# A change to a kernel

A Trainium2 kernel in Tile. Each change is traced through the code before it is run; then its result is given, and at the end why.

## The inputs

From the reference program:

~~~python
D_MODEL = 1024
BATCH = 1
SEQ = 512
DEPTH = 2
N_MIXERS = 2
N_CONV_LAYERS = (DEPTH + 1) // 2
N_MLA_LAYERS = DEPTH // 2
N_DENSE_LAYERS = (DEPTH + 1) // 2
N_MOE_LAYERS = DEPTH // 2
CONV_WIDTH = 3
N_HEADS = 8
QK_NOPE_DIM = 128
QK_ROPE_DIM = 64
QK_HEAD_DIM = QK_NOPE_DIM + QK_ROPE_DIM
V_HEAD_DIM = 128
Q_LORA_RANK = 384
KV_LORA_RANK = 256
ROPE_THETA = 10000.0
Q_BLOCK = 128
D_FF_DENSE = 2816
N_EXPERTS = 8
TOP_K = 2
D_FF_EXPERT = 2048
EPS = 1e-6
kernel_name = "hybrid_shortconv_mla_moe_trunk"
_drawn_inputs = setup_inputs
def setup_inputs(seed: int = 0) -> dict:
    key = jax.random.key(seed)
    ks = jax.random.split(key, 24)
    f32 = jnp.float32
    res_scale = (2 * DEPTH) ** -0.5
    def w(k, shape, fan_in, extra=1.0):
        return jax.random.normal(k, shape, f32) * (fan_in ** -0.5) * extra
    def gain(k, shape):
        return 1.0 + 0.02 * jax.random.normal(k, shape, f32)
    x = jax.random.normal(ks[0], (BATCH, SEQ, D_MODEL), f32)
    start = jax.random.randint(ks[1], (BATCH, 1), 0, 4096, dtype=jnp.int32)
    positions = (start + jnp.arange(SEQ, dtype=jnp.int32)[None, :]).astype(jnp.int32)
    return {
        "x": x,
        "positions": positions,
        "norm_mix": gain(ks[2], (DEPTH, D_MODEL)),
        "norm_ffn": gain(ks[3], (DEPTH, D_MODEL)),
        "conv_w_in": w(ks[4], (N_CONV_LAYERS, D_MODEL, 3 * D_MODEL), D_MODEL),
        "conv_w": w(ks[5], (N_CONV_LAYERS, CONV_WIDTH, D_MODEL), CONV_WIDTH),
        "conv_w_out": w(ks[6], (N_CONV_LAYERS, D_MODEL, D_MODEL), D_MODEL, res_scale),
        "mla_w_down": w(ks[7], (N_MLA_LAYERS, D_MODEL, Q_LORA_RANK + KV_LORA_RANK + QK_ROPE_DIM), D_MODEL),
        "mla_q_a_norm": gain(ks[8], (N_MLA_LAYERS, Q_LORA_RANK)),
        "mla_kv_a_norm": gain(ks[9], (N_MLA_LAYERS, KV_LORA_RANK)),
        "mla_w_uq": w(ks[10], (N_MLA_LAYERS, Q_LORA_RANK, N_HEADS * QK_HEAD_DIM), Q_LORA_RANK),
        "mla_w_ukv": w(ks[11], (N_MLA_LAYERS, KV_LORA_RANK, N_HEADS * (QK_NOPE_DIM + V_HEAD_DIM)), KV_LORA_RANK),
        "mla_q_norm": gain(ks[12], (N_MLA_LAYERS, QK_HEAD_DIM)),
        "mla_k_norm": gain(ks[13], (N_MLA_LAYERS, QK_HEAD_DIM)),
        "mla_w_o": w(ks[14], (N_MLA_LAYERS, N_HEADS * V_HEAD_DIM, D_MODEL), N_HEADS * V_HEAD_DIM, res_scale),
        "ffn_w_gate": w(ks[15], (N_DENSE_LAYERS, D_MODEL, D_FF_DENSE), D_MODEL),
        "ffn_w_up": w(ks[16], (N_DENSE_LAYERS, D_MODEL, D_FF_DENSE), D_MODEL),
        "ffn_w_down": w(ks[17], (N_DENSE_LAYERS, D_FF_DENSE, D_MODEL), D_FF_DENSE, res_scale),
        "moe_router": w(ks[18], (N_MOE_LAYERS, D_MODEL, N_EXPERTS), D_MODEL),
        "moe_w_gate": w(ks[19], (N_MOE_LAYERS, N_EXPERTS, D_MODEL, D_FF_EXPERT), D_MODEL),
        "moe_w_up": w(ks[20], (N_MOE_LAYERS, N_EXPERTS, D_MODEL, D_FF_EXPERT), D_MODEL),
        "moe_w_down": w(ks[21], (N_MOE_LAYERS, N_EXPERTS, D_FF_EXPERT, D_MODEL), D_FF_EXPERT, res_scale),
    }
def setup_inputs(seed=0):
    import zlib
    import numpy as np
    out = dict(_drawn_inputs(seed))
    spreads = {}
    factors = {'norm_ffn': 2.747,
     'mla_q_a_norm': 8.0,
     'mla_kv_a_norm': 7.525,
     'mla_q_norm': 8.0,
     'mla_k_norm': 8.0}
    for name, (base, spread) in spreads.items():
        noise = np.random.default_rng([zlib.crc32(name.encode()), seed]).standard_normal(out[name].shape)
        drawn = base * np.exp(spread * noise) if base else spread * noise
        out[name] = __import__('jax').numpy.asarray(drawn.astype(out[name].dtype))
    for name, factor in factors.items():
        out[name] = (out[name] * factor).astype(out[name].dtype)
    return out
~~~

## The kernel

This version passes the check below. Parts that the changes do not touch are left out, as marked.

~~~python
import math
from contextlib import ExitStack
import concourse.bass as bass
import concourse.tile as tile
from concourse import mybir
from concourse.bass import ds
from concourse._compat import with_exitstack
F32 = mybir.dt.float32
F32R = mybir.dt.float32r
BF16 = mybir.dt.bfloat16
I32 = mybir.dt.int32
AF = mybir.ActivationFunctionType
ALU = mybir.AluOpType
AX = mybir.AxisListType
PSUM = bass.MemoryType.PSUM
DRAM = bass.MemoryType.DRAM
P = 128
T = 512
D = 1024
NB = D // P
TB = T // P
EPS = 1e-6
H = 8
NE = 8
CAP = 152
HC = CAP // 2
# ... lines 27 to 32 stand in the diff
V_QA = 56
V_KVA = 59
V_QN = 61
V_KN = 62
NV = 63
class Stream:
    def __init__(self, nc, raw_pool, pool, chunks, ahead, raws):
        self.nc, self.raw_pool, self.pool, self.chunks = nc, raw_pool, pool, chunks
        self.ahead, self.raws = ahead, raws
        self.limit = self.raw_limit = len(chunks)
        self.n_raw = self.n_split = self.n_lo = 0
        self.raw, self.hi, self.lo = {}, {}, {}
        self.k, self.j, self.manual = -1, TW, False
    def load(self, parts=1):
        src, w, _ = self.chunks[self.n_raw]
        wt = CW if self.chunks[self.n_raw][2] is F32R else w
        t = self.raw_pool.tile([P, wt], F32, name="w_raw", tag="w_raw", bufs=self.raws)
        s = w // parts
        for i in range(parts):
            self.nc.sync.dma_start(t[:, i * s:(i + 1) * s], src[:, i * s:(i + 1) * s])
            if parts > 1:
                yield
        self.raw[self.n_raw] = t
        self.n_raw += 1
    def split_hi(self):
# ... lines 58 to 60 left out
        hi = self.pool.tile([P, wt], F32R, name="w_hi", tag="w_hi", bufs=self.ahead + 1)
        self.nc.scalar.copy(hi[:, :w], self.raw[k][:, :w])
        self.hi[k] = hi
        self.n_split += 1
    def split_lo(self):
# ... lines 66 to 68 left out
        lo = self.pool.tile([P, wt], lo_dt, name="w_lo", tag="w_lo", bufs=self.ahead + 1)
        self.nc.vector.tensor_tensor(lo[:, :w], self.raw.pop(k)[:, :w], self.hi[k][:, :w].bitcast(F32), ALU.subtract)
        self.lo[k] = lo
        self.n_lo += 1
    def split(self, parts=1):
        if parts == 1:
            self.split_hi()
            self.split_lo()
            return
        k = self.n_split
        raw = self.raw.pop(k)
        hi = self.pool.tile([P, CW], F32R, name="w_hi", tag="w_hi", bufs=self.ahead + 1)
        lo = self.pool.tile([P, CW], F32R, name="w_lo", tag="w_lo", bufs=self.ahead + 1)
        n = 2048 // parts
        for i in range(parts):
            s = slice(i * n, (i + 1) * n)
            self.nc.scalar.copy(hi[:, s], raw[:, s])
            self.nc.vector.tensor_tensor(lo[:, s], raw[:, s], hi[:, s].bitcast(F32), ALU.subtract)
        self.hi[k], self.lo[k] = hi, lo
        self.n_split += 1
        self.n_lo += 1
    def chunk(self):
        self.k += 1
        if self.manual:
            return self.hi[self.k], self.lo[self.k]
        while self.n_split < min(self.k + self.ahead + 1, self.limit):
            while self.n_raw < min(self.n_split + self.raws, self.raw_limit):
                list(self.load())
            self.split()
        self.hi.pop(self.k - 1, None)
        self.lo.pop(self.k - 1, None)
        return self.hi[self.k], self.lo[self.k]
# ... lines 101 to 113 left out
def hybrid_trunk_kernel(ctx, tc, xT_in, pos_in, vecs_in, rope_g, invf_in, ident_in, cst_in, info_in, dslot_in, gain_in,
                        tab_init, w_a, w_hp, w_o, router_in, w_moe, out):
    nc = tc.nc
    mm = nc.tensor.matmul
    act = nc.scalar.activation
    tt = nc.vector.tensor_tensor
    ts = nc.vector.tensor_scalar
    stt = nc.vector.scalar_tensor_tensor
    cpool = ctx.enter_context(tc.tile_pool(name="cpool", bufs=1))
    spool = ctx.enter_context(tc.tile_pool(name="spool", bufs=2))
    dram = ctx.enter_context(tc.tile_pool(name="dram", bufs=1, space=DRAM))
    NA = 52
    chunks = [(w_a[i], 2048, F32R) for i in range(NA)]
# ... lines 127 to 130 left out
    n_dense = len(chunks)
    chunks += [(w_moe[i], 2048, BF16) for i in range(NE * 24)]
    xctx, wctx = ExitStack(), ExitStack()
    def right(c, name):
        return c.enter_context(tc.tile_pool(name=name, bufs=1, side="right"))
    xT = right(ctx, "xtpool").tile([P, NB, T], F32, name="xT")
    xpool = right(xctx, "xpool")
    ws = Stream(nc, right(wctx, "rpool"), right(wctx, "wpool"), chunks, 1, 2)
    ws.limit = n_dense
    ws.raw_limit = n_dense
    vec = cpool.tile([P, NV], F32, name="vec")
    nc.gpsimd.dma_start(vec, vecs_in)
    first = ws.load(8)
# ... lines 144 to 147 left out
    ident = cpool.tile([P, P], F32, name="ident")
    nc.gpsimd.dma_start(ident, ident_in)
    ones = cpool.tile([P, P], F32, name="ones")
# ... lines 151 to 161 left out
    rhl = cpool.tile([P, NB, 2 * NE], F32R, name="rhl")
# ... lines 163 to 185 left out
    def rsqrt_s(out_t, m):
        n = 1
        for d in m.shape[1:]:
            n *= d
        h = mhalf[:, 0:n]
        if len(m.shape) == 3:
            h = h.rearrange("p (a b) -> p a b", a=m.shape[1])
        nc.gpsimd.tensor_tensor(out_t, m, h, ALU.pow)
    def col(i):
        return vec[:, i:i + 1]
    def row3(ps, n, xh, xl):
        for kc in range(n):
            wh, wl = ws.block()
            mm(ps, wh, xh[:, kc, :], start=kc == 0, stop=False)
            mm(ps, wh, xl[:, kc, :], start=False, stop=False)
            mm(ps, wl, xh[:, kc, :], start=False, stop=kc == n - 1)
# ... lines 202 to 214 left out
    def sumsq(acc, kb, src, pool):
        if kb == 0:
            act(acc, src, AF.Square)
        else:
            sq = pool.tile([P, T], F32, name="sq", tag="sq")
            act(sq, src, AF.Square)
            tt(acc, acc, sq, ALU.add)
    def split_x(xs, kb, g, pool):
        xh, xl, acc = xs
# ... lines 224 to 226 left out
    def tok_sums(ps, acc):
        for tb in range(TB):
            mm(ps[:, tb:tb + 1], acc[:, tb * P:(tb + 1) * P], ones[:, 0:1], start=True, stop=True)
    with tc.tile_pool(name="dn", bufs=1) as dn, tc.tile_pool(name="dt", bufs=2) as dt, \
            tc.tile_pool(name="dps", bufs=8, space=PSUM) as dps:
        def psum():
            return dps.tile([P, T], F32, name="ps", tag="ps")
# ... lines 234 to 241 left out
        xs = new_xs()
# ... lines 243 to 251 left out
        for i in range(NB):
            pc, pu, pb = psum(), psum(), psum()
# ... lines 254 to 276 left out
        xs = new_xs()
        for fo in range(NB):
            ps = psum()
            row3(ps, NB, gh, gl)
            tt(xT[:, fo, :], ps, xT[:, fo, :], ALU.add)
            split_x(xs, fo, V_FFN0, dt)
        for half in range(2):
            ah = dn.tile([P, 11, T], F32R, name="ah")
            al = dn.tile([P, 11, T], F32R, name="al")
            for f in range(11):
                pg, pu = psum(), psum()
                row3(pg, NB, xs[0], xs[1])
                row3(pu, NB, xs[0], xs[1])
                if half == 0 and f == 0:
                    r = norm_bcast(xs[2])
# ... lines 292 to 296 left out
                tt(u, u, g, ALU.mult)
                nc.scalar.copy(ah[:, f, :], u)
                tt(al[:, f, :], u, ah[:, f, :].bitcast(F32), ALU.subtract)
            if half == 1:
                xs = new_xs()
            for fo in range(NB):
                ps = psum()
                row3(ps, 11, ah, al)
                tt(xT[:, fo, :], ps, xT[:, fo, :], ALU.add)
                if half == 1:
# ... lines 307 to 360 stand in the diff
        act(junk[:, 0:64], kr_t[:, tb, :], AF.Square, accum_out=ssr[:, tb:tb + 1])
    tt(ssr, ssr, r1sq, ALU.mult)
    def rope(dst, src, tb4, nh, which):
        t = [tables[:, which, i, :, None, :].to_broadcast([P, TB, nh, 32]) for i in range(4)]
        a = mt.tile([P, TB, nh, 32], F32, name="ra", tag="ra", bufs=1)
        b = mt.tile([P, TB, nh, 32], F32, name="rb2", tag="rb2", bufs=1)
        x1, x2 = src[:, :, :, 0:32], src[:, :, :, 32:64]
        tt(a, x1, t[0], ALU.mult)
        tt(b, x2, t[1], ALU.mult)
        tt(dst[:, :, :, 0:32], a, b, ALU.subtract)
        a = mt.tile([P, TB, nh, 32], F32, name="ra", tag="ra", bufs=1)
        b = mt.tile([P, TB, nh, 32], F32, name="rb2", tag="rb2", bufs=1)
        tt(a, x2, t[2], ALU.mult)
        tt(b, x1, t[3], ALU.mult)
        tt(dst[:, :, :, 32:64], a, b, ALU.add)
    kr = mp.tile([P, TB, 1, 64], F32, name="kr")
    rope(kr, kr_t[:, :, None, :], TB, 1, 1)
    def bc(ap, shape):
        return ap[:, :, None].to_broadcast(shape)
    def split_ps(hi, lo, ps, g=None):
        if g is None:
            nc.scalar.copy(hi, ps)
            tt(lo, ps, hi.bitcast(F32), ALU.subtract)
# ... lines 384 to 389 stand in the diff
    qk_ar = [quarter(part, 1) for part in "hl"]
    b8 = [P, TB, 2]
# ... lines 392 to 411 stand in the diff
                mm(ps, ch[:, 3 + kc, t_s], wl[:, w_s], start=False, stop=False)
                mm(ps, cl[:, 3 + kc, t_s], wh[:, w_s], start=False, stop=kc == 1)
            pv = ps.rearrange("p (h k d) -> p h k d", h=2, k=2)
            nc.scalar.copy(s.k_sb[:, tb], pv[:, :, 0, :])
            for h in range(2):
# ... lines 417 to 426 stand in the diff
                mm(ps[:, 0:384], ch[:, kc, t_s], wl[:, w_s], start=False, stop=False)
                mm(ps[:, 0:384], cl[:, kc, t_s], wh[:, w_s], start=False, stop=kc == 2)
            nc.scalar.copy(s.q_sb[:, tb], ps[:, 0:384].rearrange("p (h d) -> p h d", h=2))
# ... lines 430 to 442 stand in the diff
            rsqrt_s(s_k, ssk)
            tt(a_k, s_k, bc(s_ckv, b8), ALU.mult)
# ... lines 445 to 482 stand in the diff
                i += 1
# ... lines 484 to 495 stand in the diff
            s.p = p
            return p
# ... lines 498 to 510 stand in the diff
                mm(ps[:, k_s], vh[:, kb, h, :], s.pt[0][:, kb, k_s], start=kb == 0, stop=False)
# ... lines 512 to 573 stand in the diff
    wmoe = ctx.enter_context(tc.tile_pool(name="wmoe", bufs=1, reuse_waits="tile"))
    fp = ctx.enter_context(tc.tile_pool(name="fp", bufs=2, reuse_waits="tile"))
    octx, pctx = ExitStack(), ExitStack()
# ... lines 577 to 585 stand in the diff
    man.enter_context(tc.manual_schedule())
# ... lines 587 to 596 stand in the diff
        if fo >= 2:
            logits(fo - 2)
        tt(xT[:, fo, :], ps, xT[:, fo, :], ALU.add)
        xh = ot.tile([P, T], F32R, name="xhr", bufs=3)
        xl = ot.tile([P, T], F32R, name="xlr", bufs=3)
        nc.scalar.copy(xh, xT[:, fo, :])
        if fo > 0:
            pxh, pxl = split[fo - 1]
            tt(pxl, xT[:, fo - 1, :], pxh.bitcast(F32), ALU.subtract)
        split[fo] = xh, xl
        sq = acc if fo == 0 else ot.tile([P, T], F32, name="sq", tag="sq")
        act(sq, xT[:, fo, :], AF.Square)
        if 0 < fo < NB - 1:
            nc.gpsimd.tensor_tensor(acc, acc, sq, ALU.add)
    tt(xl, xT[:, NB - 1, :], xh.bitcast(F32), ALU.subtract)
    tr = [[None, quarter(part, 1)] for part in "hl"]
    hps = []
    def rows_mm(i):
        hf, tb = divmod(i, TB)
        ps = ops.tile([P, T], F32, name="ps", tag="ps")
        hps.append(ps)
        for j in range(4):
            nc.tensor.transpose(ps[:, j * P:(j + 1) * P], xT[:, hf * 4 + j, tb * P:(tb + 1) * P], ident)
    def rows_ev(i):
        hf, tb = divmod(i, TB)
        hi, lo = tr[0][hf][:, tb, :], tr[1][hf][:, tb, :]
        act(hi, hps[i], AF.Copy, scale=r3[:, tb:tb + 1])
# ... lines 624 to 638 stand in the diff
    gpool = right(gctx, "gpool")
    gain = gpool.tile([P, D], F32, name="gain")
    nc.gpsimd.dma_start(gain, gain_in)
    class Expert:
        def __init__(s, block_row):
            s.block_row = block_row
        def select(s, e, eng):
            s.oh = fp.tile([P, TB, CAP], BF16, name="oh", bufs=1)
            for tb in range(TB):
                eng.tensor_scalar(s.oh[:, tb, :], iota, pos[:, tb, e:e + 1], None, op0=ALU.is_equal)
        def find(s, e):
            ps = ips.tile([P, 2, 2, 4], F32, name="ip")
            for k, c in enumerate((0, 3 + 3 * e)):
                for hf in range(2):
                    for tb in range(TB):
                        mm(ps[0:HC, k, hf, 0:3], s.oh[:, tb, hf * HC:(hf + 1) * HC], info[:, tb, c:c + 3],
                           start=tb == 0 and hf == 0 and k == 0, stop=tb == TB - 1 and hf == 1 and k == 1)
            s.place(ps[0:HC])
        def place(s, pv):
            idf = fp.tile([HC, 2, 2], F32, name="idf", bufs=2)
            s.ids = fp.tile([HC, 2, 2], I32, name="ids", bufs=2)
            nc.vector.tensor_reduce(idf[:, :, 0], pv[:, 0, :, 0:2], axis=AX.X, op=ALU.add)
            tt(idf[:, :, 1], pv[:, 0, :, 2], dslot, ALU.mult)
            tt(idf[:, :, 1], idf[:, :, 0], idf[:, :, 1], ALU.subtract)
            tt(idf[:, :, 1], idf[:, :, 1], dslot, ALU.add)
# ... lines 664 to 667 left out
            nc.vector.tensor_reduce(s.gate, pv[:, 1, :, 0:3], axis=AX.X, op=ALU.add)
            s.gate_ap = lambda hf: s.gate[:, hf:hf + 1]
        def gather(s):
            s.xr = late[0].tile([HC, 2, D], F32, name="xr")
# ... lines 672 to 675 left out
        def hold(s):
            s.xe = ep.tile([P, NB, 2, CAP], F32R, name="xe")
            s.xb = ep.tile([P, NB, CAP], BF16, name="xb")
        def load_mm(s, g):
            if g == 0:
                s.hold()
            f0, f1 = ((0, 3), (3, 6), (6, 8))[g]
            ps = tps.tile([P, T], F32, name="tp", tag="tp")
            s.pv = ps[:, 0:(f1 - f0) * CAP].rearrange("p (f s) -> p f s", s=CAP)
            for f in range(f0, f1):
                for hf in range(2):
                    nc.tensor.transpose(s.pv[:, f - f0, hf * HC:(hf + 1) * HC],
                                        s.xr[:, hf, f * P:(f + 1) * P], ident[0:HC, 0:HC])
# ... lines 689 to 696 stand in the diff
                for part in ((1, 0) if flip else (0, 1)):
                    for i, p in enumerate(ps):
                        for kc in kcs:
                            first = kc == order[0] and part == (1 if flip else 0)
                            final = kc == (late or order)[-1] and part == (0 if flip else 1)
                            if part == 0:
                                mm(p[:, 0:2 * CAP], hl[i][kc][0], x2[:, kc, :, :], start=first, stop=final)
                            else:
                                mm(p[:, 0:CAP], hl[i][kc][1], xb[:, kc, :], start=first, stop=final)
        def hidden_mm(s, f, flip):
            if f == 0:
# ... lines 708 to 710 left out
            b = s.block_row(2 * NB)
            s.row([s.ps[:, 0], s.ps[:, 1]], [b[0:NB], b[NB:]], NB, s.xe, s.xb, flip)
        def hidden_add(s):
            s.p2 = ep2.tile([P, 2, CAP], F32, name="p2")
            nc.scalar.copy(s.p2, s.ps[:, :, CAP:2 * CAP])
            tt(s.p2, s.ps[:, :, 0:CAP], s.p2, ALU.add)
# ... lines 717 to 720 left out
        def hidden_split(s, f):
            nc.scalar.copy(s.ae[:, f, 0, :], s.sg)
# ... lines 723 to 751 left out
    ep = ctx.enter_context(tc.tile_pool(name="ep", bufs=2, reuse_waits="tile"))
    octx = ExitStack()
    ot = octx.enter_context(tc.tile_pool(name="ot2", bufs=1, reuse_waits="tile"))
# ... lines 755 to 759 left out
    def ot1(shape, name, dt=F32):
        return ot.tile(shape, dt, name=name, tag=name)
    for part in range(2):
        tr[part][0] = quarter("hl"[part], 0)
    ws.pool = wmoe
    ws.ahead, ws.limit, ws.manual = 2, len(chunks), True
    ws.split_hi()
    ws.split_hi()
    sel = ot1([P, TB + 1, NE], "sel", BF16)
    nc.gpsimd.memset(sel[:, TB, :], 0.0)
    sel_b = sel[:, 0:TB, :]
    m4 = small([TB], "m4")
    r3 = small([TB], "r3")
    lg = ot1(sh3, "lg")
    nc.vector.tensor_reduce(lg, pl.rearrange("p t k e -> p t e k"), axis=AX.X, op=ALU.add)
    a = lg[:, :, None, :].to_broadcast(sh4)
    b = lg[:, :, :, None].to_broadcast(sh4)
    cmp = ot1(sh4, "cmp")
    eq = ot1(sh4, "eq")
    tt(eq, a, b, ALU.is_equal)
    tt(cmp, a, b, ALU.is_gt)
    low = lower.rearrange("p (a b) -> p a b", a=NE)
    tt(eq, eq, low[:, None, :, :].to_broadcast(sh4), ALU.mult)
    ts(m4, pss, 1.0 / D, EPS, op0=ALU.mult, op1=ALU.add)
    rsqrt_s(r3, m4)
    tt(cmp, cmp, eq, ALU.add)
# ... lines 786 to 792 stand in the diff
    mx = ot1([P, TB], "mx4")
    nc.vector.tensor_reduce(mx, lg, axis=AX.X, op=ALU.max)
    pos = cpool.tile(sh3, F32, name="pos")
    stt(pos, pc[:, 0:TB, :], 1.0, sel_b, op0=ALU.add, op1=ALU.mult)
    ex = [Expert(static_row) for e in range(NE)]
    oh2 = ot1([P, TB, 2, CAP], "oh2", F32R)
    shc = [P, 2, CAP]
    for tb in range(TB):
        tt(oh2[:, tb], iota[:, None, :].to_broadcast(shc), bc(pos[:, tb, 0:2], shc), ALU.is_equal)
    ex[0].select(0, nc.gpsimd)
    for e in range(2):
        ex[e].hold()
    for i in range(8):
        rows_ev(i)
        if i < 4:
            rows_mm(i + 4)
    for f in range(NB):
        ps = ops.tile([P, T], F32, name="ps", tag="ps")
        pv = ps[:, 0:2 * CAP].rearrange("p (e s) -> p e s", e=2)
        for part in range(2):
            for tb in range(TB):
                mm(pv, tr[part][f // 4][:, tb, (f % 4) * P:(f % 4 + 1) * P], oh2[:, tb],
# ... lines 815 to 823 stand in the diff
            ws.split_hi()
    ws.split_lo()
    tt(lg, lg, bc(mx, sh3), ALU.subtract)
    tt(lg, lg, bc(r3, sh3), ALU.mult)
    act(lg, lg, AF.Exp)
    gts = cpool.tile(sh3, F32, name="gts")
    tt(gts, lg, sel_b, ALU.mult)
    gs = ot1([P, TB], "gs")
    nc.vector.tensor_reduce(gs, gts, axis=AX.X, op=ALU.add)
    nc.vector.reciprocal(gs, gs)
    tt(gts, gts, bc(gs, sh3), ALU.mult)
# ... lines 835 to 840 left out
    extra = cpool.tile([P, NE + 1], I32, name="extra")
    nx = ot1([P, NE], "nx")
    nx2 = ot1([P, NE], "nx2")
    ts(nx, pc[:, TB, :], float(CAP), None, op0=ALU.is_gt)
    for i in (2, 3):
        ts(nx2, pc[:, TB, :], float(i * CAP), None, op0=ALU.is_gt)
        tt(nx, nx, nx2, ALU.add)
    nc.vector.tensor_copy(extra[:, 0:NE], nx)
# ... lines 849 to 853 left out
    ep2 = ctx.enter_context(tc.tile_pool(name="ep2", bufs=2, reuse_waits="tile"))
    gps = ctx.enter_context(tc.tile_pool(name="gps", bufs=2, space=PSUM, reuse_waits="tile"))
    tps = ctx.enter_context(tc.tile_pool(name="tps", bufs=3, space=PSUM, reuse_waits="tile"))
    base = {}
    def base_mm(g):
        tb, hf = divmod(g, 2)
# ... lines 860 to 863 left out
        tb, hf = divmod(g, 2)
# ... lines 865 to 867 left out
    def hrow_piece(tb):
        hs = gpool.tile([P, D], F32, name="hs", bufs=2)
        for hf in range(2):
            h = hs[:, hf * T:(hf + 1) * T]
            hi, lo = [t[hf][:, tb, :].bitcast(F32) for t in tr]
# ... lines 873 to 876 left out
    for e in range(NE):
        x, nxt, prv = ex[e], ex[e + 1] if e + 1 < NE else None, ex[e - 1] if e else None
# ... lines 879 to 954 left out
        for tb in range(TB):
# ... lines 956 to 989 left out
def rope_tables(tc, cpool, mt, pos_in, invf_in, rope_g):
    nc = tc.nc
    act = nc.scalar.activation
    tt = nc.vector.tensor_tensor
    ts = nc.vector.tensor_scalar
# ... lines 995 to 1021 left out
    act(cos, ang, AF.Sin, scale=0.5)
# ... lines 1023 to 1033 left out
def _host(inp):
# ... lines 1035 to 1039 left out
    def blocks(w):
        k, n = w.shape
        return w.reshape(k // P, P, n // P, P).transpose(2, 0, 1, 3)
    def pack(b):
        b = b.reshape(-1, TW, P, P)
        return b.transpose(0, 2, 1, 3).reshape(-1, P, TW * P)
    x = a["x"][0]
    xT = np.ascontiguousarray(x.T.reshape(NB, P, T).transpose(1, 0, 2))
    pos = np.ascontiguousarray(a["positions"].reshape(TB, P).T)
    qn, kn = a["mla_q_norm"][0], a["mla_k_norm"][0]
    vecs = np.concatenate([fm(a["norm_mix"][0]), fm(a["norm_ffn"][0]), fm(a["norm_mix"][1]), fm(a["norm_ffn"][1]),
                           fm(a["conv_w"][0][0]), fm(a["conv_w"][0][1]), fm(a["conv_w"][0][2]),
                           fm(a["mla_q_a_norm"][0]), fm(a["mla_kv_a_norm"][0]), fm(qn[:128]), fm(kn[:128])], 1)
    assert vecs.shape == (P, NV)
    rope_g = np.ascontiguousarray(np.broadcast_to(np.concatenate([qn[128:], kn[128:]])[None], (P, 128)))
    invf = np.ascontiguousarray(np.broadcast_to(
        (10000.0 ** (-np.arange(0, 64, 2) / 64.0)).astype(f)[None], (P, 32)))
    ident = np.eye(P, dtype=f)
    ci = blocks(a["conv_w_in"][0])
    ci = np.stack([ci[8:16], ci[16:24], ci[0:8]], 1).reshape(-1, P, P)
    co = blocks(a["conv_w_out"][0]).reshape(-1, P, P)
    g, u, d = (blocks(a[n][0]) for n in ("ffn_w_gate", "ffn_w_up", "ffn_w_down"))
    ff = []
    for h in range(2):
        s = slice(11 * h, 11 * h + 11)
# ... lines 1065 to 1071 stand in the diff
    w_hp = np.concatenate([uq, ukv], 2)
    w_o = blocks(a["mla_w_o"][0]).reshape(NB, 4, 2, P, P).transpose(1, 0, 2, 3, 4)
    w_o = pack(w_o.reshape(-1, P, P))
    router = np.ascontiguousarray(a["moe_router"][0].reshape(NB, P, NE).transpose(1, 0, 2))
    w_moe = np.empty((NE, 24, P, TW * P), f)
    for e in range(NE):
        g, u, d = (blocks(a[n][0, e]) for n in ("moe_w_gate", "moe_w_up", "moe_w_down"))
        w_moe[e, :16] = pack(np.stack([g, u], 1).reshape(-1, P, P))
        w_moe[e, 16:] = pack(d.reshape(-1, P, P))
    w_moe = w_moe.reshape(NE * 24, P, TW * P)
    tri = np.triu(np.ones((P, P), f), 1)
    causal = np.where(np.arange(P)[None, :] <= np.arange(P)[:, None], 0.0, -1e30).astype(f)
    ebase = np.broadcast_to((np.arange(NE) * ROWS - 1).astype(f)[None], (P, NE))
    lower = np.broadcast_to((np.arange(NE)[None, :] < np.arange(NE)[:, None]).astype(f).reshape(1, 64), (P, 64))
    tok = np.arange(T, dtype=f).reshape(TB, P).T
    iota = np.broadcast_to(np.arange(1, CAP + 1, dtype=f)[None], (P, CAP))
    info = np.zeros((P, TB, 3), f)
    info[:, :, 0] = np.arange(P)[:, None]
    info[:, :, 1] = (np.arange(TB) * P)[None]
    info[:, :, 2] = 1.0
    gain = np.ascontiguousarray(np.broadcast_to(a["norm_ffn"][1][None], (P, D)))
    dslot = np.ascontiguousarray((T + np.arange(CAP)).astype(f).reshape(2, HC).T)
    cst = np.ascontiguousarray(np.concatenate([tri, causal, ebase, lower, tok, iota], 1))
    tab = np.zeros((NE * ROWS, 16), np.int32)
    tab[:, 1] = T + np.arange(NE * ROWS) % CAP
# ... lines 1097 to 1114 left out
~~~

## The check

Each version is built for the chip and then run in the instruction-level simulator with its race detector on. The run must end, and the outputs must be finite and agree with the reference within bounds. A version can fail by a data race, a semaphore race, a deadlock, NaN or inf, wrong values, a read of memory that it has not written, or a refusal by the build. The simulator fills memory that was never written with NaN and refuses most reads of bytes that still belong to an earlier tile. Tile gives a tile its slot at its first write; tiles of one tag take their slots in the order in which the code first writes them, while other ready work may be reordered; a deadlock over slots is found when the kernel is built. The race detector takes semaphore waits and drains, with what follows from them, as order. Queue order serves between TensorE's matmuls and transposes, except in the row-tile case below; on another engine it does not order a compute instruction's write after an earlier compute instruction's read, whatever the distance. It also counts as data races, when nothing orders them, two engines on one PSUM bank and 32-partition quadrant, reads included; two matmuls from different row tiles of one tiling mode into one bank and quadrant; and two Pool instructions in which different Q7 cores both read or both write the same 16 partitions, the cores being counted from each operand's start partition. A wait on an engine's compute instruction covers its earlier compute instructions. Most reads of SBUF or PSUM bytes last written under another tensor's name are refused, padding included.

## Change 1, to the kernel above

~~~diff
--- before.py
+++ after.py
@@ -27,6 +27,7 @@
 ROWS = 640
 NF = 16
 CW = 2176
+NFS = 4
 TW = 16
 V_MIX0, V_FFN0, V_MIX1, V_FFN1 = 0, 8, 16, 24
 V_CONV = 32
@@ -307,54 +308,55 @@
                     split_x(xs, fo, V_MIX1, dt)
     mctx = ExitStack()
     mp = mctx.enter_context(tc.tile_pool(name="mp", bufs=1))
-    mps = mctx.enter_context(tc.tile_pool(name="mps", bufs=8, space=PSUM))
-    def psum():
-        return mps.tile([P, T], F32, name="ps", tag="ps")
-    def small(shape, name):
-        return spool.tile([P] + shape, F32, name=name, tag=f"s_{name}")
+    mps = mctx.enter_context(tc.tile_pool(name="mps", bufs=1, space=PSUM))
+    def psum(tag="fs"):
+        return mps.tile([P, T], F32, name=tag, tag=tag, bufs=NFS if tag == "fs" else 8 - NFS)
+    def small(shape, name, bufs=2):
+        return spool.tile([P] + shape, F32, name=name, tag=f"s_{name}", bufs=bufs)
     m1ctx = ExitStack()
     mt = m1ctx.enter_context(tc.tile_pool(name="m1", bufs=2))
     ch = mp.tile([P, 5, T], F32R, name="ch")
     cl = mp.tile([P, 5, T], F32R, name="cl")
     acc_q = mt.tile([P, T], F32, name="acc_q", bufs=1)
     acc_kv = mt.tile([P, T], F32, name="acc_kv", bufs=1)
-    for i in range(5):
-        ps = psum()
+    m = cpool.tile([P, 12], F32, name="m12")
+    rs = cpool.tile([P, 12], F32, name="rs12")
+    r1sq = cpool.tile([P, 4], F32, name="r1sq")
+    r1, s_cq, s_ckv = rs[:, 0:4], rs[:, 4:8], rs[:, 8:12]
+    def down_row(i):
+        ps = psum("ps")
         row3(ps, NB, xs[0], xs[1])
         g = V_QA + i
         act(ch[:, i, :], ps, AF.Copy, scale=col(g))
+        sumsq(acc_q if i < 3 else acc_kv, i if i < 3 else i - 3, ps, mt)
         stt(cl[:, i, :], ps, col(g), ch[:, i, :].bitcast(F32), op0=ALU.mult, op1=ALU.subtract)
-        sumsq(acc_q if i < 3 else acc_kv, i if i < 3 else i - 3, ps, mt)
-    ps = psum()
+    def token_scale(c, acc, n):
+        ps = psum()
+        tok_sums(ps[:, 0:4], acc)
+        mc = m[:, c:c + 4]
+        if c:
+            tt(mc, ps[:, 0:4], r1sq, ALU.mult)
+            ts(mc, mc, 1.0 / n, EPS, op0=ALU.mult, op1=ALU.add)
+        else:
+            ts(mc, ps[:, 0:4], 1.0 / n, EPS, op0=ALU.mult, op1=ALU.add)
+        rsqrt_s(rs[:, c:c + 4], mc)
+        if c:
+            tt(rs[:, c:c + 4], rs[:, c:c + 4], r1, ALU.mult)
+        else:
+            tt(r1sq, r1, r1, ALU.mult)
+    ps = psum("ps")
     row3(ps, NB, xs[0], xs[1])
     kr_raw = mt.tile([P, T], F32, name="kr_raw")
     nc.scalar.copy(kr_raw, ps)
-    pss = psum()
-    tok_sums(pss[:, 0:4], xs[2])
-    tok_sums(pss[:, 4:8], acc_q)
-    tok_sums(pss[:, 8:12], acc_kv)
+    token_scale(0, xs[2], D)
     pst = psum()
     kr_t = mt.tile([P, TB, 64], F32, name="kr_t")
     for tb in range(TB):
         nc.tensor.transpose(pst[:, tb * 64:(tb + 1) * 64], kr_raw[0:64, tb * P:(tb + 1) * P], ident[0:64, 0:64])
     nc.vector.tensor_copy(kr_t, pst[:, 0:256].rearrange("p (t d) -> p t d", t=TB))
-    m = cpool.tile([P, 12], F32, name="m12")
-    rs = cpool.tile([P, 12], F32, name="rs12")
-    ts(m[:, 0:4], pss[:, 0:4], 1.0 / D, EPS, op0=ALU.mult, op1=ALU.add)
-    rsqrt_s(rs[:, 0:4], m[:, 0:4])
-    r1 = rs[:, 0:4]
-    r1sq = cpool.tile([P, 4], F32, name="r1sq")
-    tt(r1sq, r1, r1, ALU.mult)
-    tt(m[:, 4:8], pss[:, 4:8], r1sq, ALU.mult)
-    tt(m[:, 8:12], pss[:, 8:12], r1sq, ALU.mult)
-    ts(m[:, 4:8], m[:, 4:8], 1.0 / 384, EPS, op0=ALU.mult, op1=ALU.add)
-    ts(m[:, 8:12], m[:, 8:12], 1.0 / 256, EPS, op0=ALU.mult, op1=ALU.add)
-    rsqrt_s(rs[:, 4:12], m[:, 4:12])
-    tt(rs[:, 4:8], rs[:, 4:8], r1, ALU.mult)
-    tt(rs[:, 8:12], rs[:, 8:12], r1, ALU.mult)
-    s_cq, s_ckv = rs[:, 4:8], rs[:, 8:12]
-    sc2 = cpool.tile([P, 8], F32, name="sc2")
-    tt(sc2, rs[:, 4:12], rs[:, 4:12], ALU.mult)
+    for i in (3, 4):
+        down_row(i)
+    token_scale(8, acc_kv, 256)
     ssr = cpool.tile([P, 4], F32, name="ssr")
     junk = mt.tile([P, 192], F32, name="junk", bufs=1)
     for tb in range(TB):
@@ -384,6 +386,11 @@
         else:
             act(hi, ps, AF.Copy, scale=g)
             stt(lo, ps, g, hi.bitcast(F32), op0=ALU.mult, op1=ALU.subtract)
+    for i in range(3):
+        down_row(i)
+    token_scale(4, acc_q, 384)
+    sc2 = cpool.tile([P, 8], F32, name="sc2")
+    tt(sc2, rs[:, 4:12], rs[:, 4:12], ALU.mult)
     m1ctx.close()
     mt = mctx.enter_context(tc.tile_pool(name="mt", bufs=2))
     o_ar = [quarter(part, 0) for part in "hl"]
@@ -392,20 +399,21 @@
     class Pair:
         def __init__(s, hp):
             s.hp = hp
+            s.n_h, s.n_o = (0, 1, 2, 4)[hp], (3, 5, 6, 7)[hp]
             s.o = [t[:, 2 * (hp % 2):2 * (hp % 2) + 2, :] for t in o_ar]
             s.qr = [t[:, hp % 2, :] for t in qk_ar]
             s.kr = [t[:, 2 + hp % 2, :] for t in qk_ar]
             s.qT, s.kT, s.pt = {}, {}, {}
         def begin(s):
-            s.w = ws.chunk()
+            s.w = ws.hi[NA + s.n_h], ws.lo[NA + s.n_h]
             s.q_sb = mp.tile([P, TB, 2, 192], F32, name="q_sb")
             s.k_sb = mp.tile([P, TB, 2, P], F32, name="k_sb")
             s.v = [mt.tile([P, TB, 2, P], F32R, name=n) for n in ("vh", "vl")]
             s.ssq, s.ssk = small([TB, 2], "ssq"), small([TB, 2], "ssk")
-        def proj_kv(s, tb):
+        def proj_kv(s, tb, tag):
             wh, wl = s.w
             t_s = slice(tb * P, (tb + 1) * P)
-            ps = psum()
+            ps = psum(tag)
             for kc in range(2):
                 w_s = slice(1152 + kc * 512, 1152 + (kc + 1) * 512)
                 mm(ps, ch[:, 3 + kc, t_s], wh[:, w_s], start=kc == 0, stop=False)
@@ -417,10 +425,10 @@
                 junk = mt.tile([P, 192], F32, name="junk", bufs=1)
                 act(junk[:, 0:P], pv[:, h, 0, :], AF.Square, accum_out=s.ssk[:, tb, h:h + 1])
             split_ps(s.v[0][:, tb], s.v[1][:, tb], pv[:, :, 1, :], s_ckv[:, tb:tb + 1])
-        def proj_q(s, tb):
+        def proj_q(s, tb, tag):
             wh, wl = s.w
             t_s = slice(tb * P, (tb + 1) * P)
-            ps = psum()
+            ps = psum(tag)
             for kc in range(3):
                 w_s = slice(kc * 384, (kc + 1) * 384)
                 mm(ps[:, 0:384], ch[:, kc, t_s], wh[:, w_s], start=kc == 0, stop=False)
@@ -430,13 +438,9 @@
             for h in range(2):
                 junk = mt.tile([P, 192], F32, name="junk", bufs=1)
                 act(junk, ps[:, h * 192:(h + 1) * 192], AF.Square, accum_out=s.ssq[:, tb, h:h + 1])
-        def projections(s):
-            return [lambda tb=tb: s.proj_kv(tb) for tb in range(TB)] + \
-                [lambda tb=tb: s.proj_q(tb) for tb in range(TB)]
-        def scales(s):
-            s_q, s_k = small([TB, 2], "s_q"), small([TB, 2], "s_k")
-            a_k = small([TB, 2], "a_k")
-            ssq, ssk = s.ssq, s.ssk
+        def k_scales(s):
+            s_k, a_k = small([TB, 2], "s_k"), small([TB, 2], "a_k")
+            ssk = s.ssk
             tt(ssk, ssk, bc(sc2[:, 4:8], b8), ALU.mult)
             tt(ssk, ssk, bc(ssr, b8), ALU.add)
             ts(ssk, ssk, 1.0 / 192, EPS, op0=ALU.mult, op1=ALU.add)
@@ -445,38 +449,50 @@
             tt(s_k, s_k, bc(r1, b8), ALU.mult)
             s.krh = mp.tile([P, TB, 2, 64], F32, name="krh")
             for h in range(2):
+                nc.gpsimd.tensor_tensor(s.krh[:, :, h, :], kr[:, :, 0, :],
+                                        s_k[:, :, h:h + 1].to_broadcast([P, TB, 64]), ALU.mult)
+            for h in range(2):
                 nc.gpsimd.tensor_tensor(s.k_sb[:, :, h, :], s.k_sb[:, :, h, :],
                                         a_k[:, :, h:h + 1].to_broadcast([P, TB, P]), ALU.mult)
-                nc.gpsimd.tensor_tensor(s.krh[:, :, h, :], kr[:, :, 0, :],
-                                        s_k[:, :, h:h + 1].to_broadcast([P, TB, 64]), ALU.mult)
+        def q_scales(s):
+            s_q = small([TB, 2], "s_q")
+            ssq = s.ssq
+            s.qro = mp.tile([P, TB, 2, 64], F32, name="qro")
+            rope(s.qro, s.q_sb[:, :, :, 128:192], TB, 2, 0)
             tt(ssq, ssq, bc(sc2[:, 0:4], b8), ALU.mult)
             ts(ssq, ssq, 1.0 / 192, EPS, op0=ALU.mult, op1=ALU.add)
             rsqrt_s(s_q, ssq)
             tt(s_q, s_q, bc(s_cq, b8), ALU.mult)
             ts(s_q, s_q, 192.0 ** -0.5, None, op0=ALU.mult)
             s.s_q = s_q
-            s.qro = mp.tile([P, TB, 2, 64], F32, name="qro")
-            rope(s.qro, s.q_sb[:, :, :, 128:192], TB, 2, 0)
+        def prepare(s, tag="fs"):
+            s.begin()
+            for tb in range(TB):
+                s.proj_kv(tb, tag)
+            s.k_scales()
+            for tb in range(TB):
+                s.proj_q(tb, tag)
+            s.q_scales()
+            s.transposed(s.kr, lambda tb: s.krh[:, tb], None)
+            for h in range(2):
+                s.qT[h] = [mt.tile([P, T], F32R, name=n) for n in ("qTh", "qTl")]
+                s.kT[h] = [mt.tile([P, T], F32R, name=n) for n in ("kTh", "kTl")]
+                s.transposed(s.kT[h], lambda tb: s.k_sb[:, tb, h, :], col(V_KN))
+                s.transposed(s.qT[h], lambda tb: s.q_sb[:, tb, h, 0:P], col(V_QN))
+                if h == 0:
+                    s.transposed(s.qr, lambda tb: s.qro[:, tb], None)
         def transposed(s, dst, src, g):
             ps = psum()
             for tb in range(TB):
                 nc.tensor.transpose(ps[:, tb * P:(tb + 1) * P], src(tb), ident)
             split_ps(dst[0], dst[1], ps, g)
-        def trans_rope(s):
-            s.transposed(s.qr, lambda tb: s.qro[:, tb], None)
-            s.transposed(s.kr, lambda tb: s.krh[:, tb], None)
-        def trans(s, h):
-            s.qT[h] = [mt.tile([P, T], F32R, name=n) for n in ("qTh", "qTl")]
-            s.kT[h] = [mt.tile([P, T], F32R, name=n) for n in ("kTh", "kTl")]
-            s.transposed(s.qT[h], lambda tb: s.q_sb[:, tb, h, 0:P], col(V_QN))
-            s.transposed(s.kT[h], lambda tb: s.k_sb[:, tb, h, :], col(V_KN))
         def scores(s, h, qb):
             if qb == 0:
                 s.pt = [mp.tile([P, TB, T], F32R, name=n) for n in ("pth", "ptl")]
             n = (qb + 1) * P
             q_s = slice(qb * P, n)
             rp = slice(64 * h, 64 * h + 64)
-            ps = psum()
+            ps = psum("ps")
             i = 0
             for a, b in ((0, 0), (0, 1), (1, 0)):
                 mm(ps[:, 0:n], s.qT[h][a][:, q_s], s.kT[h][b][:, 0:n], start=i == 0, stop=False)
@@ -484,12 +500,12 @@
             for a, b in ((0, 0), (0, 1), (1, 0)):
                 mm(ps[:, 0:n], s.qr[a][rp, q_s], s.kr[b][rp, 0:n], start=False, stop=False)
             mm(ps[:, q_s], ident_b, mask_b, start=False, stop=True)
-            mx = small([1], "mx")
+            mx = small([1], "mx", 4)
             nc.vector.tensor_reduce(mx, ps[:, 0:n], axis=AX.X, op=ALU.max)
             sq_ap = s.s_q[:, qb, h:h + 1]
             ts(mx, mx, sq_ap, -1.0, op0=ALU.mult, op1=ALU.mult)
-            p = mt.tile([P, T], F32, name="p")
-            rsum = small([1], "rsum")
+            p = mt.tile([P, T], F32, name="p", bufs=3)
+            rsum = small([1], "rsum", 4)
             act(p[:, 0:n], ps[:, 0:n], AF.Exp, bias=mx, scale=sq_ap, accum_out=rsum)
             nc.vector.reciprocal(rsum, rsum)
             ts(p[:, 0:n], p[:, 0:n], rsum, None, op0=ALU.mult)
@@ -498,13 +514,13 @@
         def probs(s, h, qb, p):
             n = (qb + 1) * P
             q_s = slice(qb * P, n)
-            pt = psum()
+            pt = psum("ps")
             for kb in range(qb + 1):
                 nc.tensor.transpose(pt[:, kb * P:(kb + 1) * P], p[:, kb * P:(kb + 1) * P], ident)
             split_ps(s.pt[0][:, 0:qb + 1, q_s], s.pt[1][:, 0:qb + 1, q_s],
                      pt[:, 0:n].rearrange("p (k q) -> p k q", q=P))
         def values(s, h):
-            ps = psum()
+            ps = psum("ps")
             vh, vl = s.v
             for kb in range(TB):
                 k_s = slice(kb * P, T)
@@ -512,62 +528,44 @@
                 mm(ps[:, k_s], vh[:, kb, h, :], s.pt[1][:, kb, k_s], start=False, stop=False)
                 mm(ps[:, k_s], vl[:, kb, h, :], s.pt[0][:, kb, k_s], start=False, stop=kb == TB - 1)
             split_ps(s.o[0][:, h, :], s.o[1][:, h, :], ps)
-        def out_row(s, fo, after=None):
-            ps = psum()
-            row3(ps, 2, s.o[0], s.o[1])
-            tt(xT[:, fo, :], ps, xT[:, fo, :], ALU.add)
-            if after:
-                after(fo)
-        def outs(s):
-            return [lambda fo=fo: s.out_row(fo) for fo in range(NB)]
-        def head_mm(s, ps, fo, h):
+        def head_mm(s, ps, fo, h, first=True, last=True):
             b_s = slice((2 * fo + h) * P, (2 * fo + h + 1) * P)
-            mm(ps, s.wo[0][:, b_s], s.o[0][:, h, :], start=True, stop=False)
+            mm(ps, s.wo[0][:, b_s], s.o[0][:, h, :], start=first, stop=False)
             mm(ps, s.wo[0][:, b_s], s.o[1][:, h, :], start=False, stop=False)
-            mm(ps, s.wo[1][:, b_s], s.o[0][:, h, :], start=False, stop=True)
-        def head_row(s, fo, h):
-            if fo == 0:
-                s.wo = ws.chunk()
-            ps = psum()
-            s.head_mm(ps, fo, h)
-            tt(xT[:, fo, :], ps, xT[:, fo, :], ALU.add)
-    def attend(pr, h, fill):
-        per = -(-len(fill) // TB)
-        prev = None
-        for qb in range(TB):
-            p = pr.scores(h, qb)
-            for f in fill[qb * per:(qb + 1) * per]:
-                f()
-            if prev is not None:
-                pr.probs(h, qb - 1, prev)
-            prev = p
-        pr.probs(h, TB - 1, prev)
-        pr.values(h)
+            mm(ps, s.wo[1][:, b_s], s.o[0][:, h, :], start=False, stop=last)
+        def out_rows(s, heads):
+            s.wo = ws.hi[NA + s.n_o], ws.lo[NA + s.n_o]
+            for fo in range(NB):
+                ps = psum()
+                for h in heads:
+                    s.head_mm(ps, fo, h, h == heads[0], h == heads[-1])
+                tt(xT[:, fo, :], ps, xT[:, fo, :], ALU.add)
+        def attend(s, h):
+            p = {}
+            for qb in range(TB + 1):
+                if qb < TB:
+                    p[qb] = s.scores(h, qb)
+                if qb:
+                    s.probs(h, qb - 1, p[qb - 1])
+            s.values(h)
+    def next_chunk():
+        if ws.n_raw < ws.raw_limit:
+            list(ws.load())
+        ws.split()
     pairs = [Pair(hp) for hp in range(4)]
-    pairs[0].begin()
-    for f in pairs[0].projections():
-        f()
-    pairs[0].scales()
-    pairs[0].trans_rope()
-    pairs[0].trans(0)
-    pairs[0].trans(1)
+    pairs[0].prepare("ps")
+    next_chunk()
     for hp in range(4):
-        nxt = pairs[hp + 1] if hp < 3 else None
-        wo = pairs[hp - 1].outs() if hp else []
-        fill = []
-        if nxt:
-            nxt.begin()
-            fill = nxt.projections()
-        else:
-            fill, wo = wo, [lambda fo=fo: pairs[3].head_row(fo, 0) for fo in range(NB)]
-        attend(pairs[hp], 0, fill)
-        if nxt:
-            nxt.scales()
-        attend(pairs[hp], 1, wo)
-        if nxt:
-            nxt.trans_rope()
-            nxt.trans(0)
-            nxt.trans(1)
+        for h in range(2):
+            pairs[hp].attend(h)
+        if hp < 3:
+            pairs[hp + 1].prepare()
+            next_chunk()
+        if hp:
+            pairs[hp - 1].out_rows((0, 1))
+        if hp < 3:
+            next_chunk()
+    pairs[3].out_rows((0,))
     acc = xpool.tile([P, T], F32, name="acc")
     mctx.close()
     mraw = ctx.enter_context(tc.tile_pool(name="mraw", bufs=1, reuse_waits="tile"))
@@ -577,9 +575,13 @@
     ot = octx.enter_context(tc.tile_pool(name="ot", bufs=2, reuse_waits="tile"))
     ips = ctx.enter_context(tc.tile_pool(name="ips", bufs=1, space=PSUM, reuse_waits="tile"))
     lps = pctx.enter_context(tc.tile_pool(name="lps", bufs=1, space=PSUM, reuse_waits="tile"))
-    ops = pctx.enter_context(tc.tile_pool(name="ops", bufs=4, space=PSUM, reuse_waits="tile"))
-    pl = lps.tile([P, TB, 2, NE], F32, name="pl")
-    ws.raw_pool, ws.raws, ws.raw_limit = mraw, 5, len(chunks)
+    ops = pctx.enter_context(tc.tile_pool(name="ops", bufs=5, space=PSUM, reuse_waits="tile"))
+    plt = lps.tile([P, T], F32, name="plt")
+    misc = lps.tile([P, T], F32, name="misc")
+    pl = misc[:, 0:64].rearrange("p (t k e) -> p t k e", t=TB, k=2)
+    pss = misc[:, 64:64 + TB]
+    pc = misc[:, 72:112].rearrange("p (t e) -> p t e", e=NE)
+    ws.k, ws.raw_pool, ws.raws, ws.raw_limit = n_dense - 1, mraw, 5, len(chunks)
     for _ in range(5):
         list(ws.load())
     man = ExitStack()
@@ -587,10 +589,8 @@
     split = {}
     def logits(fo):
         xh, xl = split.pop(fo)
-        for tb in range(TB):
-            t_s = slice(tb * P, (tb + 1) * P)
-            mm(pl[:, tb], xh[:, t_s], rhl[:, fo, :], start=fo == 0 and tb == 0, stop=False)
-            mm(pl[:, tb, 0], xl[:, t_s], rhl[:, fo, 0:NE], start=False, stop=fo == NB - 1 and tb == TB - 1)
+        mm(plt[0:2 * NE, :], rhl[:, fo, :], xh, start=fo == 0, stop=False)
+        mm(plt[0:NE, :], rhl[:, fo, 0:NE], xl, start=False, stop=fo == NB - 1)
     for fo in range(NB):
         ps = ops.tile([P, T], F32, name="ps", tag="ps")
         pairs[3].head_mm(ps, fo, 1)
@@ -624,15 +624,17 @@
         stt(lo, hps[i], r3[:, tb:tb + 1], hi.bitcast(F32), op0=ALU.mult, op1=ALU.subtract)
     for i in range(4):
         rows_mm(i)
-    pss = lps.tile([P, TB], F32, name="pss")
     logits(NB - 2)
+    logits(NB - 1)
+    lgt = ot.tile([2 * NE, T], F32, name="lgt", bufs=1)
+    nc.scalar.copy(lgt, plt[0:2 * NE, :])
+    tt(acc, acc, sq, ALU.add)
     for tb in range(TB):
         t_s = slice(tb * P, (tb + 1) * P)
-        mm(pss[:, tb:tb + 1], acc[:, t_s], ones[:, 0:1], start=tb == 0, stop=False)
-    logits(NB - 1)
+        mm(pss[:, tb:tb + 1], acc[:, t_s], ones[:, 0:1], start=tb == 0, stop=tb == TB - 1)
     for tb in range(TB):
-        t_s = slice(tb * P, (tb + 1) * P)
-        mm(pss[:, tb:tb + 1], sq[:, t_s], ones[:, 0:1], start=False, stop=tb == TB - 1)
+        nc.tensor.transpose(misc[:, tb * 2 * NE:(tb + 1) * 2 * NE], lgt[:, tb * P:(tb + 1) * P],
+                            ident[0:2 * NE, 0:2 * NE])
     octx.close()
     wctx.close()
     gctx = ExitStack()
@@ -689,8 +691,8 @@
         def load_ev(s, g):
             f0, f1 = ((0, 3), (3, 6), (6, 8))[g]
             nc.scalar.copy(s.xe[:, f0:f1, 0, :], s.pv)
+            nc.scalar.copy(s.xb[:, f0:f1, :], s.pv)
             tt(s.xe[:, f0:f1, 1, :], s.pv, s.xe[:, f0:f1, 0, :].bitcast(F32), ALU.subtract)
-            nc.scalar.copy(s.xb[:, f0:f1, :], s.pv)
         def row(s, ps, hl, n, x2, xb, flip, late=()):
             order = [k for k in range(n) if k not in late]
             for kcs in (order, list(late)):
@@ -786,7 +788,6 @@
     rank = cpool.tile(sh3, F32, name="rank")
     nc.vector.tensor_reduce(rank, cmp, axis=AX.X, op=ALU.add)
     ts(sel_b, rank, 2.0, None, op0=ALU.is_lt)
-    pc = lps.tile([P, TB + 1, NE], F32, name="pc")
     mm(pc, tri, sel, start=True, stop=False)
     for tb in range(TB):
         mm(pc[:, tb + 1:, :], ones_b, sel[:, tb:tb + 1, :].to_broadcast([P, TB - tb, NE]), start=False, stop=tb == TB - 1)
@@ -815,9 +816,10 @@
                    start=part == 0 and tb == 0, stop=part == 1 and tb == TB - 1)
         g = col(V_FFN1 + f)
         for e in range(2):
+            act(ex[e].xe[:, f, 0, :], pv[:, e], AF.Copy, scale=g)
+            act(ex[e].xb[:, f, :], pv[:, e], AF.Copy, scale=g)
+        for e in range(2):
             x = ex[e]
-            act(x.xe[:, f, 0, :], pv[:, e], AF.Copy, scale=g)
-            act(x.xb[:, f, :], pv[:, e], AF.Copy, scale=g)
             stt(x.xe[:, f, 1, :], pv[:, e], g, x.xe[:, f, 0, :].bitcast(F32), op0=ALU.mult, op1=ALU.subtract)
         if f == 3:
             ws.split_lo()
@@ -1065,7 +1067,7 @@
         ff.append(np.stack([g[s], u[s]], 1).reshape(-1, P, P))
         ff.append(d[:, s].reshape(-1, P, P))
     wd = a["mla_w_down"][0]
-    md = blocks(np.concatenate([wd, wd[:, 640:]], 1)).reshape(-1, P, P)
+    md = blocks(np.concatenate([wd[:, 640:], wd[:, 640:], wd[:, 384:640], wd[:, :384]], 1)).reshape(-1, P, P)
     w_a = pack(np.concatenate([ci, co] + ff + [md]))
     uq = a["mla_w_uq"][0].reshape(3, P, 4, 384).transpose(2, 1, 0, 3).reshape(4, P, 1152)
     ukv = a["mla_w_ukv"][0].reshape(2, P, 4, 512).transpose(2, 1, 0, 3).reshape(4, P, 1024)
~~~

### Trace

1. The hunks, in order.
- `NFS = 4` is added.
- `mps` becomes two tags, `fs` and `ps`, with 4 banks each. `small` gains `bufs`. The down projection is reordered: kr first, then rows 3 and 4, later rows 0 to 2. `token_scale` works on slices of `m12` and `rs12`.
- Rows 0 to 2, `token_scale(4, ...)` and `sc2` now stand before `m1ctx.close()`.
- `Pair` takes weights by index from `ws.hi`/`ws.lo`. The projections take a tag, and scales and transposes move into `prepare`.
- `mx` and `rsum` get 4 slots and `p` gets 3. `out_rows`, `attend` and `next_chunk` replace the fill lists.
- `ops` gets 5 banks. `plt` and `misc` replace `pl`, `pss` and `pc`, and `ws.k` is set by hand.
- Logits are computed transposed into `plt`, copied to `lgt` and transposed back into `misc`. The last `sq` is added on VectorE.
- `load_ev` and the f loop reorder evacuations. `md` is reordered on the host.

2. Does the new block order fit the host's? `md` is now `wd[:, 640:]` twice (64 + 64 = 128 columns), then 384:640, then :384. The kernel calls `row3` for kr, then i = 3, 4, then 0, 1, 2. Gains are `V_QA + i`: 59 and 60 for i = 3, 4 (`V_KVA`), and 56 to 58 for the rest. `sumsq` gets index 0 first for each accumulator (i = 3 gives 0). The order agrees.

3. Is `NA = 52` the first head chunk? Input 192 blocks, output 64, FFN 2·(176 + 88) = 528, `md` 48: 832/16 = 52. Old consumption was h0, h1, h2, o0 (in `attend(pairs[1], 1, wo)`), h3, o1, o2, o3. The new `n_h = (0,1,2,4)` and `n_o = (3,5,6,7)` give that same order.

4. Are those chunks split before use, and not yet overwritten? The last `chunk()` has k = 51. `while self.n_split < min(self.k + self.ahead + 1, ...)` reaches n_split = 53, with n_raw = 54. So `hi[52]` exists for `pairs[0]`.
- First `next_chunk`: load 54 (slot of raw 52, already split), split 53 into the slot of `hi[51]`, last read by `down_row(2)`.
- hp = 0: `prepare` reads 53; split 54 takes the slot of 52 (pair 0 projections done); split 55 takes that of 53. Live: 54, 55.
- hp = 1: `prepare` reads 54; split 56 replaces 54; `out_rows` of pair 0 reads 55; split 57 replaces 55.
- hp = 2: `prepare` reads 56; split 58 replaces 56; pair 1 reads 57; n_raw = 60 so no load; split 59 replaces 57.
- hp = 3: pair 2 reads 58, pair 3 reads 59, and `head_mm(ps, fo, 1)` reads 59 again.
Every replaced slot has had its last reader earlier in the code. n_split and n_raw end at 60, as `ws.k = n_dense - 1` = 59 needs for the MoE's chunk 60. `j` ends at `TW` after 48 blocks.

5. Does `token_scale` compute the same? c = 0: mean, rsqrt into `rs[:, 0:4]`, then `r1sq`. c = 4 or 8: times `r1sq`, over n, rsqrt, times `r1`. c = 0 runs first, and `ssr` reads `r1sq` after it. `sc2` reads `rs[:, 4:12]` after both others. `s_ckv` is first read in `proj_kv`, later still. Each column of `tok_sums` is its own group; `first_mm` clears bits and not data, as the Trainium skill states for PSUM. This closes.

6. Do the one-slot tiles in `prepare` hold? `krh`, `qro`, `q_sb`, `k_sb` are read by the transposes of their own `prepare` and rewritten only in the next. `k_scales` needs `ssk`, written by all four `proj_kv`; `q_scales` likewise. `qT`/`kT` have two slots and a pair takes both; the next pair's head 0 waits for attend of head 0, earlier in code. The `qr`, `kr` and `o` halves alternate by `hp % 2`; pair hp+1 writes the `o` half of pair hp−1 only after `out_rows` of that pair.

7. Can slots deadlock? Tag `ps` in one head: scores0, scores1, pt0, scores2, pt1, scores3, pt2, pt3, values. scores3 needs the `p` slot of p0, freed by pt0, which got its bank earlier. Transposes in `fs` may wait for a `qT` slot held by attend, which uses only `ps`. attend may wait for `out_rows` in `fs`, earlier in code. No cycle appears. Banks: 4 + 4 = 8.

8. `out_rows((0, 1))`: six matmuls per fo, start only on the first and stop on the last. `(0,)` gives first and last on head 0; the defaults close head 1 later. `w_o` blocks lie as 2·fo + h, as `b_s` indexes them.

9. PSUM in the later phase: `ips` 1, `lps` 2, `ops` 5, total 8. Logits: stationary `rhl[:, fo, :]` has 16 columns, moving `xh` 512, so `plt[0:16]` holds hi rows 0–7 and lo rows 8–15. The `xl` matmul adds on rows 0–7 where bits are set. Start falls only at fo = 0, and `plt` has its bank alone. The operands are F32R in SBUF and the output is one bank. The Trainium skill states no minimum stationary width that M = 8 would break.

10. Does `misc` survive three groups in one bank? `pss` starts at tb = 0 and its other columns find clear bits and overwrite. The transposes then overwrite columns 0–63; clearing bits leaves the `pss` data at 64–67. `mm(pc, tri, sel, start=True, ...)` covers all 40 columns 72–111, so later adds find set bits. No earlier group is open by then, so no partial sum is lost. `pl` and `pss` are read by VectorE before `sel` is made, and `pc` consumes `sel`; the accesses share one tile, so they are serialized. The transposes have K = 16 against K = 128 for the others, which is another tiling mode, and all four use row tile 0.

11. Layout: `lgt[:, tb*P:...]` is [16, 128], so the transpose gives 128 partitions × 16 columns at tb·16, matching `(t k e)` with k = hi, lo. ScalarE writes all 16 rows of `lgt` before TensorE reads, and `octx.close()` comes after.

12. Is the sum of squares complete? fo = 0 writes `acc`, 1 to 6 are added on GpSimd, and `tt(acc, acc, sq, ALU.add)` adds fo = 7 before the `pss` matmuls. `split` holds 6 and 7 for the last two `logits`, and `xl` of 7 is written just above. Closed.

13. `ops` with 5 banks: `rows_mm(0..3)` holds 4; `rows_mm(i + 4)` follows `rows_ev(i)`. The f loop still evacuates each bank fully, and `load_ev` only swaps two independent writes. The extra SBUF (2 KiB for `p`, 2 KiB for `lgt`, small scalars) is slight, and the total cannot be formed because pool lines are left out.

14. Weighing: no fault was found. The riskiest new access is `misc`, shared by three matmul groups. It closes on `mm(pc, tri, sel, start=True, stop=False)`, which comes after the readers of the other groups and covers its own columns. The hand-kept chunk indices close by the count in step 4. What remains open is the unseen space total and any builder rule for an 8-column F32R stationary operand. The forecast is a pass.

Verdict before the run: it passes the check (chance of passing: 82 in 100).

### Result

The version passed the check.

## Why change 1 passed

A near version was refused by the build:

~~~text
AssertionError: matmul: lhsT has dtype dt.float32r and rhs dt.bfloat16; when either input is float32 or float32r both must have the same dtype (the compiler back end fails NEFF generation with NCC_IBIR034 "Mixing of 32-bit and non-32-bit Matmult inputs not supported"); tensor_copy one operand into a tile of the other's dtype
  line 1110, in kernel: hybrid_trunk_kernel(tc, **args)
  line 889, in hybrid_trunk_kernel: x.hidden_mm(c, 0)
  line 710, in hidden_mm: s.row([s.ps[:, 0], s.ps[:, 1]], [b[0:NB], b[NB:]], NB, s.xe, s.xb, flip)
  line 703, in row: mm(p[:, 0:CAP], hl[i][kc][1], xb[:, kc, :], start=first, stop=final)
~~~

From that version to this one (the hunks that bear on the fault; 6 others are left out):

~~~diff
--- before.py
+++ after.py
@@ -576,7 +576,11 @@
     ips = ctx.enter_context(tc.tile_pool(name="ips", bufs=1, space=PSUM, reuse_waits="tile"))
     lps = pctx.enter_context(tc.tile_pool(name="lps", bufs=1, space=PSUM, reuse_waits="tile"))
-    ops = pctx.enter_context(tc.tile_pool(name="ops", bufs=4, space=PSUM, reuse_waits="tile"))
-    pl = lps.tile([P, TB, 2, NE], F32, name="pl")
-    ws.raw_pool, ws.raws, ws.raw_limit = mraw, 5, len(chunks)
+    ops = pctx.enter_context(tc.tile_pool(name="ops", bufs=5, space=PSUM, reuse_waits="tile"))
+    plt = lps.tile([P, T], F32, name="plt")
+    misc = lps.tile([P, T], F32, name="misc")
+    pl = misc[:, 0:64].rearrange("p (t k e) -> p t k e", t=TB, k=2)
+    pss = misc[:, 64:64 + TB]
+    pc = misc[:, 72:112].rearrange("p (t e) -> p t e", e=NE)
+    ws.k, ws.raw_pool, ws.raws, ws.raw_limit = n_dense - 1, mraw, 5, len(chunks)
     for _ in range(5):
         list(ws.load())
~~~

The change takes attention weights by index, `s.w = ws.hi[NA + s.n_h], ws.lo[NA + s.n_h]`, so the eight head chunks no longer go through `chunk()`, and `ws.k` no longer advances. It stops at 51 after the 832 blocks of `w_a` (52 chunks of 16). `next_chunk()` moves only `n_raw`, `n_split` and `n_lo`. In the MoE, manual mode makes `chunk()` run `self.k += 1` and return `self.hi[self.k], self.lo[self.k]`. The first expert chunk is 60, so `k` must be 59 beforehand. The line `ws.k, ws.raw_pool, ws.raws, ws.raw_limit = n_dense - 1, mraw, 5, len(chunks)` sets it.

The near version left `ws.k` out of that assignment. From 51, the next `chunk()` would give entry 52, which nothing popped: a float32r head chunk. The message shows exactly that pair in `hidden_mm`: a float32r `lhsT`, `hl[i][kc][1]`, against the bfloat16 `xb`. The rule that 32-bit and non-32-bit matmul inputs may not mix comes from the message. `static_row` is left out, so its call of `chunk()` is likely, not printed. Before the change, eight calls of `chunk()` carried `k` from 51 to 59, which protected the same matmul.

The trace in hindsight. Step 4 decided it: it counts the splits through chunk 59 and ties `ws.k` = 59 to the MoE's chunk 60, the reset that the near version lacked. It does not say that `chunk()` would otherwise return chunk 52. Step 14 ranks `misc` as the riskiest access, while the near version's failure was over the chunk index. The space total and the 8-column float32r stationary operand, both left open, are settled for the build and the simulator; a chip is not run. Step 4 rests on left-out lines for `n_dense` = 60, which fits the eight indices in `n_h` and `n_o`.

To carry over. When a change replaces calls that advance a stream's counter with direct indexing, check what the next counter-driven call will return, its dtype included, and that the counter is set by hand before it.
